# A change to a kernel

A Trainium2 kernel in Tile for eight cores. Each change is traced through the code before it is run; then its result is given, and at the end why.

## The inputs

From the reference program:

~~~python
D_MODEL = 1024
BATCH = 1
SEQ = 512
DEPTH = 2
HEAD_DIM = 64
ROPE_THETA = 10000.0
RMS_EPS = 1e-6
Q_BLOCK = 128
NEG_INF = -1e30
FORCE = 1e30
POOL_WINDOWS = (2, 4, 8, 16)
POOL_GROUPS = len(POOL_WINDOWS)
POOL_GROUP_DIM = D_MODEL // 16
POOL_DIM = POOL_GROUPS * POOL_GROUP_DIM
POOL_MAXW = max(POOL_WINDOWS)
NSA_HEADS = D_MODEL // 128
NSA_KV_GROUPS = 2
NSA_HPG = NSA_HEADS // NSA_KV_GROUPS
NSA_DIM = NSA_HEADS * HEAD_DIM
NSA_KV_DIM = NSA_KV_GROUPS * HEAD_DIM
CMP_BLOCK = 32
CMP_STRIDE = 16
CMP_HIDDEN = 256
SEL_BLOCK = 64
SEL_COUNT = 16
WINDOW = 512
MOBA_HEADS = 4
MOBA_DIM = MOBA_HEADS * HEAD_DIM
MOBA_BLOCK = 256
MOBA_TOPK = 3
D_FF = ((8 * D_MODEL + 3 * 256 - 1) // (3 * 256)) * 256
IN_SIZES = (POOL_DIM, NSA_DIM, 6 * NSA_KV_DIM, 3 * NSA_HEADS, 3 * MOBA_DIM, 3 * D_MODEL)
IN_COLS = sum(IN_SIZES)
kernel_name = "hybrid_pool_nsa_moba_block"
_drawn_inputs = setup_float32
def setup_float32(seed: int = 0) -> dict:
    key = jax.random.key(0)
    ks = jax.random.split(key, 20)
    f32 = jnp.float32
    def nrm(k, shape, s):
        return jax.random.normal(k, shape, f32) * s
    return {
        "x": nrm(ks[0], (BATCH, SEQ, D_MODEL), 1.0),
        "attn_norm": 1.0 + nrm(ks[1], (DEPTH, D_MODEL), 0.05),
        "w_in": nrm(ks[2], (DEPTH, D_MODEL, IN_COLS), D_MODEL ** -0.5),
        "b_in": nrm(ks[3], (DEPTH, IN_COLS), 0.02),
        "pool_w": nrm(ks[4], (DEPTH, POOL_GROUPS, POOL_GROUP_DIM, POOL_GROUP_DIM), POOL_GROUP_DIM ** -0.5),
        "pool_scale": 1.0 + nrm(ks[5], (DEPTH, POOL_DIM), 0.05),
        "cmp_pos": nrm(ks[6], (DEPTH, 2, CMP_BLOCK, HEAD_DIM), 0.1),
        "cmp_w1": nrm(ks[7], (DEPTH, 2, CMP_BLOCK * HEAD_DIM, CMP_HIDDEN), (CMP_BLOCK * HEAD_DIM) ** -0.5),
        "cmp_b1": nrm(ks[8], (DEPTH, 2, CMP_HIDDEN), 0.02),
        "cmp_w2": nrm(ks[9], (DEPTH, 2, CMP_HIDDEN, HEAD_DIM), CMP_HIDDEN ** -0.5),
        "cmp_b2": nrm(ks[10], (DEPTH, 2, HEAD_DIM), 0.02),
        "w_br_pool": nrm(ks[11], (DEPTH, POOL_DIM, D_MODEL), POOL_DIM ** -0.5),
        "w_br_nsa": nrm(ks[12], (DEPTH, NSA_DIM, D_MODEL), NSA_DIM ** -0.5),
        "w_br_moba": nrm(ks[13], (DEPTH, MOBA_DIM, D_MODEL), MOBA_DIM ** -0.5),
        "w_out": nrm(ks[14], (DEPTH, D_MODEL, D_MODEL), D_MODEL ** -0.5),
        "ffn_norm": 1.0 + nrm(ks[15], (DEPTH, D_MODEL), 0.05),
        "w_gate": nrm(ks[16], (DEPTH, D_MODEL, D_FF), D_MODEL ** -0.5),
        "w_up": nrm(ks[17], (DEPTH, D_MODEL, D_FF), D_MODEL ** -0.5),
        "w_down": nrm(ks[18], (DEPTH, D_FF, D_MODEL), D_FF ** -0.5),
        "final_norm": 1.0 + nrm(ks[19], (D_MODEL,), 0.05),
    }
def setup_float32(seed=0):
    import zlib
    import numpy as np
    out = dict(_drawn_inputs(seed))
    spreads = {}
    factors = {'cmp_pos': 2.688, 'cmp_b1': 8.0, 'cmp_b2': 7.329}
    for name, (base, spread) in spreads.items():
        noise = np.random.default_rng([zlib.crc32(name.encode()), seed]).standard_normal(out[name].shape)
        drawn = base * np.exp(spread * noise) if base else spread * noise
        out[name] = __import__('jax').numpy.asarray(drawn.astype(out[name].dtype))
    for name, factor in factors.items():
        out[name] = (out[name] * factor).astype(out[name].dtype)
    return out
def setup_inputs():
    return {k: jnp.asarray(v).astype(jnp.bfloat16) for k, v in setup_float32(0).items()}
~~~

## The kernel

This version passes the check below. Parts that the changes do not touch are left out, as marked.

~~~python
import numpy as np
import ml_dtypes
import concourse.bass as bass
import concourse.tile as tile
from concourse import mybir
BF = mybir.dt.bfloat16
F32 = mybir.dt.float32
ACT = mybir.ActivationFunctionType
ALU = mybir.AluOpType
AX = mybir.AxisListType
GROUPS = [list(range(8))]
S = 512
H = 256
D = 1024
FF = (128, 128, 96)
NEG = -1e30
EPS = 1e-6
C8 = ("core_a", "core_b", "hbm")
def input_shard_spec():
    return {
        "pool_w": (None, ("core_a", "core_b"), None, "hbm"),
        "pool_scale": (None, C8),
        "cmp_pos": (None, "core_b", None, None),
        "cmp_w1": (None, "core_b", None, "hbm"),
        "cmp_b1": (None, "core_b", "hbm"),
        "cmp_w2": (None, "core_b", "hbm", None),
        "cmp_b2": (None, "core_b", None),
        "w_br_pool": (None, None, C8),
        "w_br_nsa": (None, None, C8),
        "w_br_moba": (None, None, C8),
        "w_out": (None, None, C8),
        "ffn_norm": (None, C8),
# ... lines 33 to 38 stand in the diff
    return [4 + c, 24 + m, 16 + g, 28 + m, 20 + g, 12 + 2 * b + g, 18 + g, m, 22 + g, 32 + m]
def _tables():
    bf = ml_dtypes.bfloat16
    q = np.arange(128)
    ident = np.eye(128, dtype=np.float32)
    causal = np.where(q[None, :] <= q[:, None], 0.0, NEG)
    tok = np.arange(S).reshape(4, 128)
# ... lines 46 to 48 left out
    valid = (q >= 31).astype(np.float32).reshape(128, 1)
    inv = (10000.0 ** (-np.arange(0, 64, 2, dtype=np.float32) / 64.0)).astype(np.float32)
    ang = np.arange(S, dtype=np.float32)[:, None] * inv[None, :]
# ... lines 52 to 57 left out
    static = np.concatenate([ident, causal, cmpmask, base, valid, valid], 1).astype(np.float32).astype(bf)
    per_core = []
    for c in range(8):
# ... lines 61 to 72 left out
        hot = np.zeros((128, 16), np.float32)
        for i, row in enumerate(_bias_rows(c)):
            if i < 9:
                hot[row, i] = 1.0
            else:
                hot[row, 14 + c % 2] = 1.0
        hot[c, 10] = 1.0
        for i in range(3):
            hot[8 * i + c, 11 + i] = 1.0
        per_core.append(np.concatenate([cm, first, rest, prev, sel, hot], 1))
    return static, np.stack(per_core).astype(np.float32).astype(bf)
def kernel(tc, ins, outs):
# ... lines 85 to 88 left out
    def pool(name, bufs, space=None):
        p = tc.tile_pool(name=name, bufs=bufs, **({"space": space} if space else {}))
        pools.append(p)
        return p.__enter__()
    cp = pool("const", 1)
    wp = pool("weights", 1)
    wk = pool("work", 2)
    PS = bass.MemoryType.PSUM
    ps_mm = pool("ps_mm", 3, PS)
    ps_s = pool("ps_s", 2, PS)
    ps_t = pool("ps_t", 2, PS)
    ps_o = pool("ps_o", 1, PS)
    pid = nc.sync.partition_id()
    pida = nc.scalar.partition_id()
    x = ins["x"]
    w_in = ins["w_in"]
    b_in = ins["b_in"]
    CB = [cp.tile([64, 8, 15 + h], F32, name=f"cb{h}") for h in range(2)]
    A8 = [cp.tile([128, 2, H], BF, name=f"a8_{h}") for h in range(2)]
    B8 = [cp.tile([128, 4, H], BF, name=f"b8_{h}") for h in range(2)]
    C8b = [cp.tile([128, 2, H], BF, name=f"c8_{h}") for h in range(2)]
    M8 = [cp.tile([128, 8, H], BF, name=f"m8_{h}") for h in range(2)]
    X8 = [cp.tile([128, 8, H], BF, name=f"x8_{h}") for h in range(2)]
# ... lines 112 to 120 stand in the diff
    cst = cp.tile([128, 898], BF, name="cst")
    nc.scalar.dma_start(out=cst[:], in_=tab_static[:])
    ident = cst[:, 0:128]
    causal = cst[:, 128:256]
    cmpmask = cst[:, 256:384].rearrange("p (t n) -> p t n", n=32)
    base = cst[:, 384:896].rearrange("p (c t d) -> p c t d", c=2, t=4)
    valid = cst[:, 896:897]
    gT0 = cp.tile([128, 8], BF, name="gT0")
    nc.scalar.dma_start(out=gT0[:], in_=ins["attn_norm"][0, :].rearrange("(p j) -> p j", j=8))
    csc = cp.tile([128, 928], BF, name="csc")
    nc.scalar.dma_start(out=csc[:], in_=tab_core[bass.ds(pida, 1)].rearrange("o p f -> (o p) f"))
    base_c = csc[:, 0:512].rearrange("p (c t d) -> p c t d", c=2, t=4)
# ... lines 133 to 138 stand in the diff
    def t_slices(p):
        g = p // 4
        m = p // 2
        b = (p // 2) % 2
# ... lines 143 to 168 stand in the diff
    BGR = wp.tile([24, 2, 128], BF, name="bgr")
    BNR = wp.tile([8, 6], BF, name="bnr")
    ANR = wp.tile([8, 128], BF, name="anr")
    def load_bias(eng):
        eng.dma_start(out=BR[0:24], in_=b_in[:, 0:1536].rearrange("l (r c) -> r l c", c=64))
        eng.dma_start(out=BR[24:36], in_=b_in[:, 1560:2328].rearrange("l (r c) -> r l c", c=64))
        eng.dma_start(out=BNR[:].rearrange("p (l c) -> p l c", l=2), in_=b_in[:, 1536:1560].rearrange("l (r c) -> r l c", c=3))
        eng.dma_start(out=BGR[:], in_=b_in[:, 2328:5400].rearrange("l (r c) -> r l c", c=128))
# ... lines 177 to 188 stand in the diff
            nc.tensor.matmul(pc[:, 64:96], lhsT=hot[0:36, 15:16], rhs=BR[:, l, 32:64], start=False, stop=True)
            nc.tensor.matmul(pc[:, 96:99], lhsT=hot[0:8, 10:11], rhs=BNR[:, 3 * l : 3 * l + 3], start=True, stop=True)
            nc.scalar.copy(BTT[0:1, l, 512:611], pc[:])
        pg = ps_mm.tile([128, 7], F32, name="mm", tag="mm")
        for l in range(2):
            nc.tensor.matmul(pg[:, 3 * l : 3 * l + 3], lhsT=BGR[:, l, :], rhs=hot[0:24, 11:14], start=True, stop=True)
        nc.tensor.matmul(pg[:, 6:7], lhsT=ANR[:], rhs=hot[0:8, 10:11], start=True, stop=True)
        bgf = wp.tile([128, 7], F32, name="bgf")
        nc.vector.tensor_scalar(out=bgf[:, 0:6], in0=pg[:, 0:6], scalar1=0.5, scalar2=None, op0=ALU.mult)
        nc.vector.tensor_copy(bgf[:, 6:7], pg[:, 6:7])
        for l in range(2):
            BT.append(BTT[:, l, :])
            BG.append(bgf[:, 3 * l : 3 * l + 3])
        return bgf[:, 6:7]
    def load_gates(l, eng, p):
        wg = wp.tile([128, 8, 384], BF, name=f"wg{l}")
        for i in range(3):
            eng.dma_start(
                out=wg[:, :, i * 128 : i * 128 + 128],
                in_=w_in[l, :, bass.ds(2328 + i * 1024 + p * 128, 128)].rearrange("(p k) c -> p k c", k=8),
            )
# ... lines 210 to 217 stand in the diff
        eng.dma_start(out=w2[:, :, 0:64], in_=ins["cmp_w2"][:, 0].rearrange("l p c -> p l c"))
        pos = wp.tile([32, 2, 64], BF, name="pos")
        eng.dma_start(out=pos[:], in_=ins["cmp_pos"][:, 0].rearrange("l p c -> p l c"))
# ... lines 221 to 238 stand in the diff
            PW.append(pw[:, l, :])
            B1.append(sf[:, l : l + 1])
            B2.append(sf[0:64, 2 + l : 3 + l])
            PSC.append(sf[0:32, 4 + l : 5 + l])
            GF.append(sf[:, 6 + l : 7 + l])
    def load_br(l, eng):
        for lst, key, j in ((WA, "w_br_pool", 2), (WC, "w_br_moba", 2), (WB, "w_br_nsa", 4), (WO, "w_out", 8)):
            w = wp.tile([128, j, 128], BF, name=f"{key}{l}")
            eng.dma_start(out=w[:], in_=ins[key][l].rearrange("(p j) c -> p j c", j=j))
            lst.append(w)
    def load_ffn(l, eng):
        for lst, key in ((WGA, "w_gate"), (WUP, "w_up")):
            w = wp.tile([128, 8, 352], BF, name=f"{key}{l}", tag=("wga" if key == "w_gate" else "wup") + str(l))
            eng.dma_start(out=w[:], in_=ins[key][l].rearrange("(p j) c -> p j c", j=8))
            lst.append(w)
        wd = wp.tile([128, 22, 128], BF, name=f"w_down{l}")
        rows = ins["w_down"][l].rearrange("(c r) f -> c r f", c=8)
        for c in range(8):
            o = wd[16 * c : 16 * c + 16]
            eng.dma_start(
                out=o[:, 0:16, :].rearrange("a (q j) f -> a q (j f)", q=2),
                in_=rows[c, 0:256, :].rearrange("(q a j) f -> a q (j f)", q=2, j=8),
            )
            eng.dma_start(
                out=o[:, 16:22, :].rearrange("a j f -> a (j f)"),
# ... lines 264 to 288 stand in the diff
        if slot < 2:
            nc.scalar.mul(o, base, 0.125)
        else:
            nc.scalar.copy(o, base_c if slot == 5 else base)
    mhalf = cp.tile([128, 2], F32, name="mhalf")
    nc.vector.memset(mhalf[:], -0.5)
    onesm = cp.tile([128, 128], BF, name="onesm")
    nc.vector.memset(onesm[:], 1.0)
    ones8 = cp.tile([128, 1], BF, name="ones8")
    nc.vector.memset(ones8[:], 1.0 / D)
    half = cp.tile([128, 128], BF, name="half")
    nc.vector.tensor_scalar(out=half[:], in0=ident, scalar1=0.5, scalar2=None, op0=ALU.mult)
    idle = cp.tile([128, 256], BF, name="idle")
    nc.vector.memset(idle[:], 0.0)
    def warm(p, n):
        for _ in range(n):
            nc.tensor.matmul(p[:, 0:256], lhsT=idle[:, 0:128], rhs=idle[:], start=True, stop=True)
    xres = cp.tile([128, S], F32, name="xres")
    parity = {"std": 0, "rot": 0, "p0": 0, "vc": 0}
    def zeroed(shape, name):
        t = cp.tile(shape, BF, name=name)
# ... lines 310 to 315 left out
    QZ = zeroed([128, S], "qz")
    MZ = zeroed([128, S], "mz")
    KQ = cp.tile([128, 2, S], BF, name="kq")
    CL = cp.tile([64, S], BF, name="cl")
    V = zeroed([128, 4, 320], "v")
    TH = cp.tile([128, 4, 4], F32, name="th")
    nc.vector.memset(TH[:], 1.0)
    KC = zeroed([128, 2, 128], "kc")
    hT = {}
    def stats_cols(ms):
        rc = wk.tile([128, 2], F32, name="rc")
        nc.gpsimd.tensor_tensor(out=rc[:], in0=ms[:], in1=mhalf[:], op=ALU.pow)
        return ms, rc
    def stats_rows(st):
        ms, rc = st
        rch = wk.tile([128, 2], F32, name="rch")
        nc.vector.tensor_scalar(out=rch[:], in0=rc[:], scalar1=0.5, scalar2=None, op0=ALU.mult)
        k = parity["std"] = parity["std"] ^ 1
        nc.vector.tensor_tensor(out=SCP[k][:, :, 0], in0=ms[:], in1=rc[:], op=ALU.mult)
        pr = ps_s.tile([128, H], F32, name="sc", tag="sc")
# ... lines 336 to 340 left out
    def stats_spread(st):
        ms, rc = st
        pb = ps_s.tile([128, H], F32, name="sc", tag="sc")
        for i in range(2):
            dr = wk.tile([128, 128], BF, name="dr")
            nc.vector.tensor_scalar(out=dr[:], in0=ident, scalar1=rc[:, i : i + 1], scalar2=None, op0=ALU.mult)
            nc.tensor.matmul(pb[:, i * 128 : i * 128 + 128], lhsT=onesm[:], rhs=dr[:], start=True, stop=True)
        rb = wk.tile([128, H], BF, name="rb")
        nc.scalar.copy(rb[:], pb[:])
        return rb
    def first_norm(h):
        ht = wk.tile([128, 8, H], BF, name="ht", tag="ht")
        ms = wk.tile([128, 2], F32, name="ms")
        ss = wk.tile([128, 2], F32, name="ss")
        for tt in (2 * h, 2 * h + 1):
            i = tt % 2
            junk = wk.tile([128, D], BF, name="junk", bufs=1)
            nc.scalar.activation(junk[:], xt[h][:, i, :], ACT.Square, accum_out=ss[:, i : i + 1])
            pt = ps_t.tile([128, 8, 128], BF, name="pt", tag="pt")
            xv = xt[h][:, i, :].rearrange("p (f j) -> p j f", j=8)
            for j in range(8):
                nc.tensor.transpose(pt[:, j, :], xv[:, j, :], ident)
            nc.vector.tensor_tensor(
                out=ht[:, :, i * 128 : i * 128 + 128],
                in0=pt[:],
                in1=gT0[:].unsqueeze(2).to_broadcast([128, 8, 128]),
                op=ALU.mult,
            )
        nc.vector.tensor_scalar(out=ms[:], in0=ss[:], scalar1=1.0 / D, scalar2=EPS, op0=ALU.mult, op1=ALU.add)
        return ht[:], stats_cols(ms)
    def residual():
        pt = ps_t.tile([128, 4, 128], BF, name="pt", tag="pt")
        for tt in range(4):
            nc.tensor.transpose(pt[:, tt, :], xo[:, tt, :], ident)
        nc.scalar.copy(xres[:].rearrange("p (t f) -> p t f", t=4), pt[:])
    def next_norm(h):
        pc = ps_s.tile([128, 2], F32, name="sc", tag="sc")
        for i in range(2):
            nc.tensor.matmul(pc[:, i : i + 1], lhsT=S8[h][:, i * 128 : i * 128 + 128], rhs=ones8[:], start=True, stop=True)
        ms = wk.tile([128, 2], F32, name="ms")
        nc.vector.tensor_scalar(out=ms[:], in0=pc[:], scalar1=EPS, scalar2=None, op0=ALU.add)
        return stats_cols(ms)
    norms = {}
    def project(l, h):
        ht, st = first_norm(h) if l == 0 else (X8[h][:], None)
        rows = None
        for tt in (2 * h, 2 * h + 1):
            if l == 0 or tt % 2:
                yield
            sl = slice((tt % 2) * 128, (tt % 2) * 128 + 128)
# ... lines 391 to 402 stand in the diff
            for p, lo, hi in parts:
                nc.tensor.matmul(p[:], lhsT=std[:, sl], rhs=BT[l][:, lo:hi], start=False, stop=True)
            if tt % 2:
                norms[h] = (ht, stats_spread(st))
            t1 = wk.tile([128, 384], BF, name="t1")
            i = tt % 2
            rs = rc[:, i : i + 1]
            nc.vector.scalar_tensor_tensor(out=t1[:], in0=p1[:], scalar=rs, in1=rope[:, 0, tt, :], op0=ALU.mult, op1=ALU.mult)
            t2 = wk.tile([128, 384], BF, name="t2")
            pv = p1[:].rearrange("p (h two d) -> p h two d", two=2, d=32)
            tv = t2[:].rearrange("p (h two d) -> p h two d", two=2, d=32)
            rv = rope[:, 1, tt, :].rearrange("p (h two d) -> p h two d", two=2, d=32)
            for a in range(2):
                nc.vector.scalar_tensor_tensor(
                    out=tv[:, :, a, :], in0=pv[:, :, 1 - a, :], scalar=rs, in1=rv[:, :, a, :], op0=ALU.mult, op1=ALU.mult
# ... lines 418 to 420 left out
            nc.vector.tensor_tensor(out=r[:, 0:384], in0=t1[:], in1=t2[:], op=ALU.add)
            nc.scalar.activation(V[:, tt, 0:224], p2[:, 0:224], ACT.Copy, scale=rs)
            nc.scalar.activation(TH[:, tt, 0:3], p2[:, 224:227], ACT.Tanh, scale=rch[:, i : i + 1])
            rot[tt] = r
        yield
    rot = {}
    def transposes(l, h):
        for tt in (2 * h, 2 * h + 1):
            r = rot[tt]
            gl = slice(tt * 128, tt * 128 + 128)
            pt = ps_t.tile([128, 4, 128], BF, name="pt", tag="pt")
            for i in range(3):
                nc.tensor.transpose(pt[:, i, :], r[:, i * 128 : i * 128 + 128], ident)
            nc.tensor.transpose(pt[:, 3, :], r[:, 320:448], ident)
            nc.scalar.copy(QZ[0:64, gl], pt[0:64, 0, :])
            nc.vector.tensor_copy(KQ[:, :, gl], pt[:, 1:3, :])
            nc.vector.tensor_copy(MZ[64:128, gl], pt[64:128, 0, :])
            nc.scalar.copy(CL[:, gl], pt[0:64, 3, :])
            yield
    def compress(l, h):
# ... lines 441 to 447 left out
        for rows, src in ((slice(0, 64), span_lo), (slice(64, 128), span_up)):
            nc.vector.tensor_tensor(
                out=f[rows], in0=src, in1=posT[rows].unsqueeze(2).to_broadcast([64, 16, nb]), op=ALU.add
            )
        pz = ps_s.tile([128, nb], F32, name="sc", tag="sc")
# ... lines 453 to 455 left out
        nc.vector.tensor_scalar(out=z[:], in0=pz[:], scalar1=B1[l], scalar2=None, op0=ALU.add)
        z2 = wk.tile([128, nb], F32, name="z2", tag="z2")
        nc.vector.tensor_tensor(out=z2[:], in0=z[:], in1=z[:], op=ALU.mult)
        z3 = wk.tile([128, nb], F32, name="z3", tag="z3")
        nc.vector.tensor_scalar(out=z3[:], in0=z2[:], scalar1=0.044715, scalar2=1.0, op0=ALU.mult, op1=ALU.add)
        z4 = wk.tile([128, nb], F32, name="z4", tag="z4")
        nc.vector.tensor_tensor(out=z4[:], in0=z3[:], in1=z[:], op=ALU.mult)
        zt = wk.tile([128, nb], F32, name="zt", tag="zt")
        nc.scalar.activation(zt[:], z4[:], ACT.Tanh, scale=0.7978845608028654)
        hid = wk.tile([128, nb], BF, name="hid", tag="hid")
        nc.vector.scalar_tensor_tensor(out=hid[:], in0=zt[:], scalar=1.0, in1=z[:], op0=ALU.add, op1=ALU.mult)
        yield
        po = ps_s.tile([128, nb], F32, name="sc", tag="sc")
        nc.tensor.matmul(po[:], lhsT=W2[l], rhs=hid[:], start=True, stop=True)
        co = wk.tile([64, nb], F32, name="co", tag=f"co{h}")
        nc.vector.tensor_scalar(out=co[:], in0=po[0:64], scalar1=0.5, scalar2=B2[l], op0=ALU.mult, op1=ALU.add)
        send([(CB[h][:], co[:], "R p f -> S p R f", None)], [CB[h][:]])
        yield
# ... lines 474 to 480 stand in the diff
                nc.tensor.matmul(p[:], lhsT=WG[l][:, j, i * 128 : i * 128 + 128], rhs=ht[:, j, :], start=(j == 0), stop=(j == 7))
            gs = wk.tile([128, H], BF, name="gs")
            nc.vector.tensor_tensor(out=gs[:], in0=p[:], in1=rb[:], op=ALU.mult)
            th = wk.tile([128, H], BF, name=f"gth{i}")
# ... lines 485 to 494 stand in the diff
            o = pd[:, i * 128 : i * 128 + 128]
            nc.tensor.matmul(o, lhsT=V[:, tt, 64:192], rhs=poolm[:, 0 if tt == 0 else 1, :], start=True, stop=(tt == 0))
            if tt:
# ... lines 498 to 508 stand in the diff
        if flip[0]:
            nc.scalar.copy(o, i)
        else:
            nc.vector.tensor_copy(o, i)
    def cmp_keys(l, h):
        nb = 15 + h
        tmp = wk.tile([64, 2, 8, nb], F32, name="ctmp", tag="ctmp")
        nc.vector.tensor_tensor(
            out=tmp[:],
            in0=CB[h][:].unsqueeze(1).to_broadcast([64, 2, 8, nb]),
            in1=cmpsel.unsqueeze(3).to_broadcast([64, 2, 8, nb]),
            op=ALU.mult,
        )
        with nc.allow_low_precision("compressed keys and values are bf16 operands"):
            nc.vector.tensor_reduce(
                out=KC[0:64, :, (0 if h == 0 else 15) : 15 + 16 * h],
                in_=tmp[:].rearrange("p s r n -> p s n r"),
                axis=AX.X,
                op=ALU.add,
            )
        nn = 15 + 16 * h
        pvc = ps_t.tile([128, 128], BF, name="pt", tag="pt")
# ... lines 531 to 542 stand in the diff
        ol = slice((qt % 2) * 128, (qt % 2) * 128 + 128)
# ... lines 544 to 550 stand in the diff
            k_ = KC[:, 0, 0:nn] if b == 0 else KQ[:, 1 if b == 2 else 0, 0:w]
            nc.tensor.matmul(sc[:], lhsT=q_, rhs=k_, start=True, stop=False)
            if b == 0:
                nc.tensor.matmul(sc[:], lhsT=ident, rhs=cmpmask[:, qt, 0:nn], start=False, stop=True)
            else:
                nc.tensor.matmul(sc[:, w - 128 : w], lhsT=ident, rhs=causal, start=False, stop=True)
            nc.vector.tensor_reduce(out=m4[:, b : b + 1], in_=sc[:], axis=AX.X, op=ALU.max, negate=True)
# ... lines 558 to 571 stand in the diff
            dg = wk.tile([128, 128], BF, name="dg", tag=f"dg{b}")
            nc.vector.tensor_scalar(out=dg[:], in0=half[:], scalar1=c4[:, b : b + 1], scalar2=None, op0=ALU.mult)
            if b == 0:
                pt = ps_t.tile([128, 128], F32, name="pt", tag="pt")
                nc.tensor.matmul(pt[:], lhsT=probs[0][:], rhs=dg[:], start=True, stop=True)
                pT = wk.tile([128, 128], BF, name="pT0")
                evac(pT[:], pt[:])
            else:
                pt = ps_t.tile([128, max(nk, 2), 128], F32, name="pt", tag="pt")
                if b == 3:
                    warm(pt[:].rearrange("p k c -> p (k c)"), 4)
                for k in range(nk):
                    nc.tensor.matmul(pt[:, k, :], lhsT=probs[b][:, k * 128 : k * 128 + 128], rhs=dg[:], start=True, stop=True)
                pT = wk.tile([128, nk, 128], BF, name="pT", tag=f"pT{b}")
                evac(pT[:], pt[:, 0:nk, :])
            turned[b] = pT
        def gather(b):
            pT = turned[b]
            if b == 0:
                nc.tensor.matmul(po[:, 0, :], lhsT=pay[h, "vc"][:], rhs=pT[:], start=False, stop=True)
                return
            for k in range(nk):
                if b == 3:
                    nc.tensor.matmul(po[:, 1, :], lhsT=V[:, k, 192:320], rhs=pT[:, k, :], start=(k == 0), stop=(k == nk - 1))
                else:
                    vs = V[:, k, 128 * (b - 1) : 128 * b]
                    nc.tensor.matmul(po[:, 0, :], lhsT=vs, rhs=pT[:, k, :], start=(b == 1 and k == 0), stop=False)
        turn(3)
# ... lines 600 to 622 stand in the diff
        ts = []
        for i, (w, buf, n) in enumerate(((WA, A8, 2), (WB, B8, 4), (WC, C8b, 2))):
            p = ps_mm.tile([128, H], F32, name="mm", tag="mm")
            for j in range(n):
                nc.tensor.matmul(p[:], lhsT=w[l][:, j, :], rhs=buf[h][:, j, :], start=(j == 0), stop=(j == n - 1))
            t = wk.tile([128, H], BF, name=f"mg{i}")
            nc.vector.scalar_tensor_tensor(out=t[:], in0=ths[i][:], scalar=1.0, in1=p[:], op0=ALU.add, op1=ALU.mult)
            ts.append(t)
        u = wk.tile([128, H], BF, name="mgu")
        nc.vector.tensor_tensor(out=u[:], in0=ts[0][:], in1=ts[2][:], op=ALU.add)
        m = wk.tile([128, H], BF, name="mgp")
        nc.vector.tensor_tensor(out=m[:], in0=u[:], in1=ts[1][:], op=ALU.add)
        send([(M8[h][:], m[:], "R (a j) f -> S (R a) j f", {"j": 8})], [M8[h][:]])
        yield
    def add_residual(h, p):
        xs = xres[:, h * H : h * H + H]
        nc.vector.scalar_tensor_tensor(out=xs, in0=p[:], scalar=0.5, in1=xs, op0=ALU.mult, op1=ALU.add)
        return xs
    def send_x(h, xs, g):
        xg = wk.tile([128, H], BF, name="xg")
        nc.vector.tensor_scalar(out=xg[:], in0=xs, scalar1=g, scalar2=None, op0=ALU.mult)
        sq = wk.tile([128, H], BF, name="sq")
        nc.scalar.activation(sq[:], xs, ACT.Square)
        yield
        pq = ps_s.tile([128, H], F32, name="sc", tag="sc")
        nc.tensor.matmul(pq[:], lhsT=onesm[:], rhs=sq[:], start=True, stop=True)
        st = wk.tile([1, H], BF, name="st")
        nc.vector.tensor_copy(st[:], pq[0:1])
        send(
            [
                (X8[h][:], xg[:], "R (a j) f -> S (R a) j f", {"j": 8}),
                (S8[h][0:8], st[:], "R p f -> S (R p) f", None),
            ],
            [X8[h][:], S8[h][:]],
        )
    def out_proj(l, h):
        p = ps_mm.tile([128, H], F32, name="mm", tag="mm")
        for j in range(8):
            nc.tensor.matmul(p[:], lhsT=WO[l][:, j, :], rhs=M8[h][:, j, :], start=(j == 0), stop=(j == 7))
        yield from send_x(h, add_residual(h, p), GF[l])
        yield
    def ffn_up(l, h):
        ht = X8[h][:]
        st = rb = None
        for q, m in enumerate(FF):
            pg = ps_mm.tile([128, H], F32, name="mm", tag="mm")
            pu = ps_mm.tile([128, H], F32, name="mm", tag="mm")
            for p, w in ((pg, WGA), (pu, WUP)):
                for j in range(8):
# ... lines 672 to 677 stand in the diff
            nc.vector.tensor_tensor(out=gs[0:m, :], in0=pg[0:m, :], in1=rb[0:m, :], op=ALU.mult)
            th = wk.tile([128, H], BF, name="fth")
            nc.scalar.activation(th[0:m, :], gs[0:m, :], ACT.Tanh, scale=0.5)
            us = wk.tile([128, H], BF, name="fu")
            nc.vector.tensor_tensor(out=us[0:m, :], in0=pu[0:m, :], in1=rb[0:m, :], op=ALU.mult)
            w = wk.tile([128, H], BF, name="fw")
            nc.vector.tensor_tensor(out=w[0:m, :], in0=us[0:m, :], in1=gs[0:m, :], op=ALU.mult)
            md = wk.tile([128, H], BF, name="fm", tag=f"fm{q}")
            nc.vector.scalar_tensor_tensor(out=md[0:m, :], in0=th[0:m, :], scalar=1.0, in1=w[0:m, :], op0=ALU.add, op1=ALU.mult)
            send([(MD[h][q][:], md[0:m, :], "R (a j) f -> S (R a) j f", {"j": m // 16})], [MD[h][q][:]])
            yield
    def ffn_down(l, h):
        p = ps_mm.tile([128, H], F32, name="mm", tag="mm")
        i = 0
        for q, m in enumerate(FF):
            for j in range(m // 16):
                nc.tensor.matmul(p[:], lhsT=WDN[l][:, i, :], rhs=MD[h][q][:, j, :], start=(i == 0), stop=(i == 21))
                i += 1
            if q < 2:
                yield
        xs = add_residual(h, p)
        if l == 0:
            yield from send_x(h, xs, g1)
        else:
            final_send(h, xs)
# ... lines 703 to 731 stand in the diff
        nc.tensor.transpose(pt[:], POSB[l], ident[0:32, 0:32])
        p = wp.tile([128, 16], BF, name=f"post{l}")
        v = pt[:].rearrange("p (j two) -> p two j", two=2)
# ... lines 735 to 741 stand in the diff
            sem = cc.sems[state["i"]]
            state["i"] += 1
            total = 0
            for dst, src, pat, sizes in items:
                total += cc.remote_dma_broadcast_einops(dst, src, remote_sem=sem, repeat=pat, sizes=sizes)
            cc.wait_inc(sem, total, acquire=acquire)
        g1 = None
        def first_extras():
            nonlocal g1
# ... lines 751 to 756 stand in the diff
        def positions(l):
            make_pos(l)
            yield
# ... lines 760 to 776 stand in the diff
            if name not in made:
                kind, l = name[0], int(name[-1])
                which = name[1] if len(name) == 3 else ""
                if kind == "S":
                    made[name] = attend(l, "ABCD".index(which))
                elif name == "X0":
# ... lines 783 to 799 stand in the diff
    for p in reversed(pools):
        p.__exit__(None, None, None)
~~~

## The check

Each version is built for the chip and then run in the instruction-level simulator with its race detector on. The run must end, and the outputs must be finite and agree with the reference within bounds. A version can fail by a data race, a semaphore race, a deadlock, NaN or inf, wrong values, a read of memory that it has not written, or a refusal by the build. The simulator fills memory that was never written with NaN and refuses most reads of bytes that still belong to an earlier tile. Tile gives a tile its slot at its first write; tiles of one tag take their slots in the order in which the code first writes them, while other ready work may be reordered; a deadlock over slots is found when the kernel is built. The race detector takes semaphore waits and drains, with what follows from them, as order. Queue order serves between TensorE's matmuls and transposes, except in the row-tile case below; on another engine it does not order a compute instruction's write after an earlier compute instruction's read, whatever the distance. It also counts as data races, when nothing orders them, two engines on one PSUM bank and 32-partition quadrant, reads included; two matmuls from different row tiles of one tiling mode into one bank and quadrant; and two Pool instructions in which different Q7 cores both read or both write the same 16 partitions, the cores being counted from each operand's start partition. A wait on an engine's compute instruction covers its earlier compute instructions. Most reads of SBUF or PSUM bytes last written under another tensor's name are refused, padding included.

## Change 1, to the kernel above

~~~diff
--- before.py
+++ after.py
@@ -33,6 +33,7 @@
         "w_gate": (None, None, C8),
         "w_up": (None, None, C8),
         "w_down": (None, None, C8),
+        "final_norm": (C8,),
     }
 def _bias_rows(c):
     g, m, b = c // 4, c // 2, (c // 2) % 2
@@ -112,9 +113,10 @@
     S8 = [cp.tile([128, H], BF, name=f"s8_{h}") for h in range(2)]
     MD = [[cp.tile([128, m // 16, H], BF, name=f"md{q}_{h}") for q, m in enumerate(FF)] for h in range(2)]
     FIN = M8
+    SF = [cp.tile([128, 8, 2], F32, name=f"sfin{h}") for h in range(2)]
     for h in range(2):
         nc.vector.memset(S8[h][:], 0.0)
-    shared = [t[:] for t in CB + A8 + B8 + C8b + M8 + X8 + S8 + MD[0] + MD[1]]
+    shared = [t[:] for t in CB + SF + A8 + B8 + C8b + M8 + X8 + S8 + MD[0] + MD[1]]
     xt = [wp.tile([128, 2, D], BF, name=f"xt{h}", tag=("wga1", "wup1")[h])[:] for h in range(2)]
     xr3 = x.rearrange("b (t p) d -> (b p) t d", p=128)
     nc.sync.dma_start(out=xt[0], in_=xr3[:, 0:2, :])
@@ -133,6 +135,7 @@
     poolm = csc[:, 512:896].rearrange("p (c t) -> p c t", c=3)
     hot = csc[:, 912:928]
     cmpsel = csc[0:64, 896:912].rearrange("p (s r) -> p s r", s=2)
+    pay = {}
     WT, WG, BT, BG = [], [], [], []
     WA, WB, WC, WO, WGA, WUP, WDN = [], [], [], [], [], [], []
     W1, W2, POSB, B1, B2, PW, PSC, GF = [], [], [], [], [], [], [], []
@@ -143,26 +146,29 @@
         return [
             (0, 1, 256 + p * 64, 0, 64),
             (2, 2, 1024 + g * 64, 256, 64),
+            (5, 1, 768 + b * 128 + g * 64, 0, 64),
             (1, 2, 1560 + m * 64, 256, 64),
-            (5, 1, 768 + b * 128 + g * 64, 0, 64),
             (6, 2, 1152 + g * 64, 256, 64),
             (7, 1, m * 64, 0, 64),
             (9, 1, 2072 + p * 32, 0, 32),
             (9.5, 1, 1536 + p * 3, 0, 3),
         ]
-    def load_t(l, engs, p):
-        wt = wp.tile([128, 8, 612], BF, name=f"wt{l}", tag="wt")
-        k = 0
+    def load_t(l, eng, p):
+        wa = wp.tile([128, 8, 384], BF, name=f"wta{l}", tag="wta")
+        wb = wp.tile([128, 8, 228], BF, name=f"wtb{l}", tag="wtb")
+        WT.append((wa, wb))
         for slot, cnt, src, stride, n in t_slices(p):
             for i in range(cnt):
                 d = int(slot * 64) + 128 * i
-                eng = engs[k % len(engs)]
-                k += 1
+                w = wa if d < 384 else wb
+                d = d % 384
+                if l:
+                    nc.vector.memset(w[:, 0, d : d + 1], 0.0)
                 eng.dma_start(
-                    out=wt[:, :, d : d + n],
+                    out=w[:, :, d : d + n],
                     in_=w_in[l, :, bass.ds(src + stride * i, n)].rearrange("(p k) c -> p k c", k=8),
                 )
-        WT.append(wt)
+                yield
     BTT = wp.tile([128, 2, 612], BF, name="btt")
     nc.vector.memset(BTT[:], 0.0)
     BR = wp.tile([36, 2, 64], BF, name="br")
@@ -177,12 +183,14 @@
         eng.dma_start(out=ANR[:], in_=ins["attn_norm"][1, :].rearrange("(r c) -> r c", c=128))
     def make_bias():
         for l in range(2):
-            pb = ps_mm.tile([1, 512], F32, name="mm", tag="mm")
+            pb = ps_mm.tile([128, 512], F32, name="mm", tag="mm")
+            if l == 0:
+                warm(pb, 14)
             for i in range(8):
                 nc.tensor.matmul(
-                    pb[:, i * 64 : i * 64 + 64], lhsT=hot[0:36, i : i + 1], rhs=BR[:, l, :], start=True, stop=True
+                    pb[0:1, i * 64 : i * 64 + 64], lhsT=hot[0:36, i : i + 1], rhs=BR[:, l, :], start=True, stop=True
                 )
-            nc.scalar.copy(BTT[0:1, l, 0:512], pb[:])
+            nc.scalar.copy(BTT[0:1, l, 0:512], pb[0:1])
             pc = ps_mm.tile([1, 99], F32, name="mm", tag="mm")
             nc.tensor.matmul(pc[:, 0:64], lhsT=hot[0:36, 8:9], rhs=BR[:, l, :], start=True, stop=True)
             nc.tensor.matmul(pc[:, 64:96], lhsT=hot[0:36, 14:15], rhs=BR[:, l, 0:32], start=True, stop=False)
@@ -210,8 +218,13 @@
         WG.append(wg)
     def load_w1(l, eng):
         w1 = wp.tile([128, 16, 128], BF, name=f"w1_{l}", tag="w1")
-        eng.dma_start(out=w1[:], in_=ins["cmp_w1"][l, 0].rearrange("(j p) h -> p j h", p=128))
+        src = ins["cmp_w1"][l, 0].rearrange("(j p) h -> p j h", p=128)
         W1.append(w1)
+        for j in range(0, 16, 4):
+            if l:
+                nc.vector.memset(w1[:, j, 0:1], 0.0)
+            eng.dma_start(out=w1[:, j : j + 4, :], in_=src[:, j : j + 4, :])
+            yield
     def load_small(eng):
         w2 = wp.tile([128, 2, 128], BF, name="w2")
         nc.vector.memset(w2[:], 0.0)
@@ -221,18 +234,20 @@
         pw = wp.tile([128, 2, 128], BF, name="pw")
         nc.vector.memset(pw[:], 0.0)
         eng.dma_start(out=pw[0:64, :, 0:32], in_=ins["pool_w"][:, 0].rearrange("l p c -> p l c"))
-        sm = wp.tile([128, 8], BF, name="sm")
+        sm = wp.tile([128, 9], BF, name="sm")
         eng.dma_start(out=sm[:, 0:2], in_=ins["cmp_b1"][:, 0].rearrange("l p -> p l"))
         eng.dma_start(out=sm[0:64, 2:4], in_=ins["cmp_b2"][:, 0].rearrange("l p -> p l"))
         eng.dma_start(out=sm[0:32, 4:6], in_=ins["pool_scale"].rearrange("l p -> p l"))
         eng.dma_start(out=sm[:, 6:8], in_=ins["ffn_norm"].rearrange("l p -> p l"))
+        eng.dma_start(out=sm[:, 8:9], in_=ins["final_norm"][:].unsqueeze(1))
         return w2, pos, pw, sm
     def make_small(w2, pos, pw, sm):
-        sf = wp.tile([128, 8], F32, name="sf")
+        sf = wp.tile([128, 9], F32, name="sf")
         nc.vector.tensor_copy(sf[:, 0:2], sm[:, 0:2])
         nc.vector.tensor_scalar(out=sf[0:64, 2:4], in0=sm[0:64, 2:4], scalar1=0.5, scalar2=None, op0=ALU.mult)
         nc.vector.tensor_copy(sf[0:32, 4:6], sm[0:32, 4:6])
-        nc.vector.tensor_copy(sf[:, 6:8], sm[:, 6:8])
+        nc.vector.tensor_copy(sf[:, 6:9], sm[:, 6:9])
+        pay["fn"] = sf[:, 8:9]
         for l in range(2):
             W2.append(w2[:, l, :])
             POSB.append(pos[:, l, :])
@@ -264,25 +279,23 @@
                 in_=rows[c, 256:352, :].rearrange("(a j) f -> a (j f)", j=6),
             )
         WDN.append(wd)
-    load_t(0, [nc.sync], pid)
+    for _ in load_t(0, nc.sync, pid):
+        pass
     load_bias(nc.gpsimd)
     small = load_small(nc.gpsimd)
     nc.sync.dma_start(out=xt[1], in_=xr3[:, 2:4, :])
+    for _ in load_w1(0, nc.sync):
+        pass
+    load_gates(0, nc.sync, pid)
     xo = cp.tile([128, 4, 128], BF, name="xo")
     nc.sync.dma_start(
         out=xo[:], in_=x[0, :, bass.ds(pid * 128, 128)].rearrange("(t p) c -> p t c", p=128)
     )
-    load_w1(0, nc.sync)
-    load_gates(0, nc.sync, pid)
     load_br(0, nc.sync)
     load_ffn(0, nc.sync)
-    load_t(1, [nc.sync], pid)
-    load_w1(1, nc.sync)
     load_gates(1, nc.sync, pid)
     load_br(1, nc.sync)
     load_ffn(1, nc.sync)
-    fn = cp.tile([128, D], BF, name="fn")
-    nc.sync.dma_start(out=fn[:], in_=ins["final_norm"][:].partition_broadcast(128))
     rope = cp.tile([128, 2, 4, 384], BF, name="rope")
     for slot in range(6):
         o = rope[:, :, :, slot * 64 : slot * 64 + 64]
@@ -391,12 +404,14 @@
             p1 = ps_mm.tile([128, 384], F32, name="mm", tag="mm")
             p2 = ps_mm.tile([128, 227], F32, name="mm", tag="mm")
             parts = ((p1, 0, 384), (p2, 384, 611))
-            for p, lo, hi in parts:
+            if l == 0 and tt == 0:
+                warm(p1, 6)
+            for p, w in ((p1, WT[l][0][:]), (p2, WT[l][1][:, :, 0:227])):
                 for j in range(8):
-                    nc.tensor.matmul(p[:], lhsT=ht[:, j, sl], rhs=WT[l][:, j, lo:hi], start=(j == 0), stop=False)
-                    if st is None and j == 3:
+                    nc.tensor.matmul(p[:], lhsT=ht[:, j, sl], rhs=w[:, j, :], start=(j == 0), stop=False)
+                    if st is None and j == 0:
                         st = next_norm(h)
-                    if rows is None and p is p2 and j == 3:
+                    if rows is None and p is p2 and j == 5:
                         rows = stats_rows(st)
             rch, std = rows
             rc = st[1]
@@ -474,7 +489,7 @@
     gate = {}
     def gates(l, h):
         ht, rb = norms[h]
-        ths = []
+        ths = gate[h] = []
         for i in range(3):
             p = ps_mm.tile([128, H], F32, name="mm", tag="mm")
             for j in range(8):
@@ -485,10 +500,6 @@
             nc.scalar.activation(th[:], gs[:], ACT.Tanh, bias=BG[l][:, i : i + 1], scale=0.5)
             ths.append(th)
             yield
-        gate[h] = ths
-        pay[h, "a"] = pool_mix(l, h)
-        yield
-    pay = {}
     def pool_mix(l, h):
         pd = ps_s.tile([128, H], F32, name="sc", tag="sc")
         for i, tt in enumerate((2 * h, 2 * h + 1)):
@@ -498,11 +509,13 @@
                 nc.tensor.matmul(o, lhsT=V[:, tt - 1, 64:192], rhs=poolm[:, 2, :], start=False, stop=True)
         d = wk.tile([128, H], BF, name="d")
         nc.scalar.copy(d[:], pd[:])
+        yield
         py = ps_s.tile([128, H], F32, name="sc", tag="sc")
         nc.tensor.matmul(py[:], lhsT=PW[l], rhs=d[:], start=True, stop=True)
         a = wk.tile([32, H], BF, name="apay")
         nc.vector.tensor_scalar(out=a[:], in0=py[0:32], scalar1=PSC[l], scalar2=None, op0=ALU.mult)
-        return a
+        send([(A8[h][:], a[:], "R (a j) f -> S (R a) j f", {"j": 2})], [A8[h][:]])
+        yield
     flip = [0]
     def evac(o, i):
         flip[0] ^= 1
@@ -531,12 +544,13 @@
         nc.tensor.transpose(pvc[:], KC[:, 1, :], ident)
         vc = VC[h]
         nc.scalar.copy(vc[0:nn, 0:64], pvc[0:nn, 0:64])
-        pay[h, "b"] = wk.tile([64, H], BF, name="bpay")
-        pay[h, "c"] = wk.tile([32, H], BF, name="cpay")
         pay[h, "vc"] = vc
         yield
     def attend(l, qt):
         h = qt // 2
+        if qt % 2 == 0:
+            pay[h, "b"] = wk.tile([64, H], BF, name="bpay")
+            pay[h, "c"] = wk.tile([32, H], BF, name="cpay")
         nn = 15 + 16 * h
         nk = qt + 1
         qs = slice(qt * 128, qt * 128 + 128)
@@ -544,7 +558,7 @@
         m4 = wk.tile([128, 4], F32, name="m4")
         s4 = wk.tile([128, 4], F32, name="s4")
         probs = [None] * 4
-        for b in (1, 2, 3, 0):
+        def scores(b):
             w = nn if b == 0 else nk * 128
             sc = ps_s.tile([128, w], F32, name="sc", tag="sc")
             q_ = MZ[:, qs] if b == 3 else QZ[:, qs]
@@ -558,14 +572,19 @@
             pr = PR0[qt % 2] if b == 0 else wk.tile([128, w], BF, name="pr", tag=f"pr{b}")
             nc.scalar.activation(pr[:, 0:w], sc[:], ACT.Exp, bias=m4[:, b : b + 1], accum_out=s4[:, b : b + 1])
             probs[b] = pr
-            if b != 1:
-                yield
+        scores(1)
+        scores(2)
+        yield
+        scores(3)
+        yield
         r4 = wk.tile([128, 4], F32, name="r4")
-        nc.vector.reciprocal(r4[:], s4[:])
         c4 = wk.tile([128, 4], F32, name="c4")
-        nc.vector.scalar_tensor_tensor(out=c4[:], in0=TH[:, qt, :], scalar=1.0, in1=r4[:], op0=ALU.add, op1=ALU.mult)
-        if qt == 0:
-            nc.vector.tensor_tensor(out=c4[:, 0:1], in0=c4[:, 0:1], in1=valid, op=ALU.mult)
+        def coef(a, b):
+            nc.vector.reciprocal(r4[:, a:b], s4[:, a:b])
+            nc.vector.scalar_tensor_tensor(
+                out=c4[:, a:b], in0=TH[:, qt, a:b], scalar=1.0, in1=r4[:, a:b], op0=ALU.add, op1=ALU.mult
+            )
+        coef(1, 4)
         po = ps_o.tile([128, 2, 128], F32, name="po", tag="po")
         turned = {}
         def turn(b):
@@ -600,23 +619,24 @@
         turn(1)
         yield
         gather(3)
+        nc.scalar.copy(pay[h, "c"][:, ol], po[0:32, 1, :])
+        if qt % 2:
+            send([(C8b[h][:], pay[h, "c"][:], "R (a j) f -> S (R a) j f", {"j": 2})], [C8b[h][:]])
         turn(2)
+        yield
+        scores(0)
+        yield
         gather(1)
+        coef(0, 1)
+        if qt == 0:
+            nc.vector.tensor_tensor(out=c4[:, 0:1], in0=c4[:, 0:1], in1=valid, op=ALU.mult)
         turn(0)
         yield
         gather(2)
         gather(0)
         nc.vector.tensor_copy(pay[h, "b"][:, ol], po[0:64, 0, :])
-        nc.scalar.copy(pay[h, "c"][:, ol], po[0:32, 1, :])
         if qt % 2:
-            send(
-                [
-                    (A8[h][:], pay[h, "a"][:], "R (a j) f -> S (R a) j f", {"j": 2}),
-                    (C8b[h][:], pay[h, "c"][:], "R (a j) f -> S (R a) j f", {"j": 2}),
-                    (B8[h][:], pay[h, "b"][:], "R (a j) f -> S (R a) j f", {"j": 4}),
-                ],
-                [A8[h][:], B8[h][:], C8b[h][:]],
-            )
+            send([(B8[h][:], pay[h, "b"][:], "R (a j) f -> S (R a) j f", {"j": 4})], [B8[h][:]])
         yield
     def merge(l, h):
         ths = gate[h]
@@ -672,6 +692,8 @@
                     nc.tensor.matmul(p[0:m, :], lhsT=w[l][:, j, 128 * q : 128 * q + m], rhs=ht[:, j, :], start=(j == 0), stop=(j == 7))
                     if st is None and j == 3:
                         st = next_norm(h)
+                if w is WGA:
+                    yield
             if rb is None:
                 rb = stats_spread(st)
             gs = wk.tile([128, H], BF, name="fg")
@@ -703,29 +725,39 @@
         yield
     def final_send(h, xs):
         xb = wk.tile([128, H], BF, name="xb")
-        nc.vector.tensor_copy(xb[:], xs)
+        nc.vector.tensor_scalar(out=xb[:], in0=xs, scalar1=pay["fn"], scalar2=None, op0=ALU.mult)
+        sq = wk.tile([128, H], BF, name="sq")
+        nc.scalar.activation(sq[:], xs, ACT.Square)
         pt = ps_t.tile([128, 2, 128], BF, name="pt", tag="pt")
         for i in range(2):
             nc.tensor.transpose(pt[:, i, :], xb[:, i * 128 : i * 128 + 128], ident)
         fp = wk.tile([128, H], BF, name="fp")
-        nc.scalar.copy(fp[:].rearrange("p (t f) -> p t f", t=2), pt[:])
-        send([(FIN[h][:], fp[:], "R p f -> S p R f", None)], [FIN[h][:]])
+        nc.vector.tensor_copy(fp[:].rearrange("p (t f) -> p t f", t=2), pt[:])
+        pc = ps_s.tile([128, 2], F32, name="sc", tag="sc")
+        for i in range(2):
+            nc.tensor.matmul(pc[:, i : i + 1], lhsT=sq[:, i * 128 : i * 128 + 128], rhs=ones8[:], start=True, stop=True)
+        st = wk.tile([128, 2], F32, name="fst")
+        nc.scalar.copy(st[:], pc[:])
+        send(
+            [(SF[h][:], st[:], "R p f -> S p R f", None), (FIN[h][:], fp[:], "R p f -> S p R f", None)],
+            [FIN[h][:], SF[h][:]],
+        )
     def final(h):
+        ms = wk.tile([128, 2], F32, name="ms")
+        nc.vector.tensor_reduce(out=ms[:], in_=SF[h][:].rearrange("p r t -> p t r"), axis=AX.X, op=ALU.add)
+        m2 = wk.tile([128, 2], F32, name="m2")
+        nc.vector.tensor_scalar(out=m2[:], in0=ms[:], scalar1=EPS, scalar2=None, op0=ALU.add)
+        _, rc = stats_cols(m2)
         for i in range(2):
             tt = 2 * h + i
             v = FIN[h][:, :, i * 128 : i * 128 + 128]
-            junk = wk.tile([128, 8, 128], BF, name="junk2", tag="junk", bufs=1)
-            ss = wk.tile([128, 1], F32, name="ss1")
-            nc.scalar.activation(junk[:], v, ACT.Square, accum_out=ss[:])
-            r0 = wk.tile([128, 1], F32, name="r0")
-            nc.vector.tensor_scalar(out=r0[:], in0=ss[:], scalar1=1.0 / D, scalar2=EPS, op0=ALU.mult, op1=ALU.add)
-            r1 = wk.tile([128, 1], F32, name="r1")
-            nc.gpsimd.tensor_tensor(out=r1[:], in0=r0[:], in1=mhalf[:, 0:1], op=ALU.pow)
             y = wk.tile([128, 8, 128], BF, name="y", tag="ht")
-            nc.vector.scalar_tensor_tensor(
-                out=y[:], in0=v, scalar=r1[:], in1=fn[:].rearrange("p (r f) -> p r f", r=8), op0=ALU.mult, op1=ALU.mult
-            )
-            nc.sync.dma_start(out=out[0, tt * 128 : tt * 128 + 128, :].rearrange("p (r f) -> p r f", r=8), in_=y[:])
+            if i:
+                nc.scalar.activation(y[:], v, ACT.Copy, scale=rc[:, i : i + 1])
+            else:
+                nc.vector.tensor_scalar(out=y[:], in0=v, scalar1=rc[:, i : i + 1], scalar2=None, op0=ALU.mult)
+            eng = nc.scalar if i else nc.sync
+            eng.dma_start(out=out[0, tt * 128 : tt * 128 + 128, :].rearrange("p (r f) -> p r f", r=8), in_=y[:])
     POST = []
     def make_pos(l):
         pt = ps_t.tile([64, 32], BF, name="pt", tag="pt")
@@ -735,7 +767,7 @@
         nc.vector.tensor_copy(p[0:64, :], v[:, 0, :])
         nc.vector.tensor_copy(p[64:128, :], v[:, 1, :])
         POST.append(p)
-    nsem = 34
+    nsem = 44
     state = {"i": 0}
     with tc.collective(replica_groups=GROUPS, shared_outs=shared, sems=nsem) as cc:
         def send(items, acquire):
@@ -751,6 +783,9 @@
             g1 = make_bias()
             make_small(*small)
             yield
+        def later():
+            yield from load_t(1, nc.sync, pid)
+            yield from load_w1(1, nc.sync)
         def rest():
             residual()
             yield
@@ -760,17 +795,21 @@
         def finish(h):
             final(h)
             yield
+        early = [
+            "TA X TA TA OP RA TB RA SA GA CA SA GA SB CA GA PA SB PA Y TB",
+            "TA TA DB0 OP RA DB0 DB0 RA SA GA DB0 CA SA GA SB CA GA PA SB PA TB",
+        ]
+        tail = (
+            "TB L SA L RB SA KA GB SA SB L SA RB L SA SB L SB GB L SC SB L SB CB SC L GB SD L CB PB SC L SD PB L MA SC "
+            "L KB SC SD L SC SD L SC OA SD L SD OA SD UA UA UA MB UA UA UA DA OB DA OB DA"
+        )
+        late = [" DA UB UB UB UB UB UB", " UB UB UB UB UB UB FA DB DB DB FB"]
         order = [
-            "TA0 X0 TA0 TA0 OP0 RA0 TB0 RA0 SA0 GA0 CA0 SA0 GA0 CA0 SB0 GA0 GA0 TB0 SB0 KA0 SA0 TB0 SA0 SB0 RB0 SA0 SA0 "
-            "SB0 RB0 SC0 SB0 SB0 CB0 GB0 SC0 CB0 SD0 Y0 GB0 MA0 GB0 SD0 GB0 KB0 SC0 SC0 OA0 SC0 SD0 OA0 SC0 SD0 SD0 SD0 "
-            "UA0 UA0 MB0 UA0 DA0 OB0 DA0 OB0 DA0 DA0 UB0 UB0 UB0",
-            "TA1 TA1 DB0 OP1 RA1 DB0 DB0 RA1 SA1 DB0 GA1 CA1 SA1 GA1 CA1 SB1 GA1 GA1 TB1 SB1 KA1 SA1 TB1 SA1 SB1 RB1 SA1 SA1 "
-            "SB1 RB1 SC1 SB1 SB1 CB1 GB1 SC1 CB1 SD1 GB1 MA1 GB1 SD1 GB1 KB1 SC1 SC1 OA1 SC1 SD1 OA1 SC1 SD1 SD1 SD1 "
-            "UA1 UA1 MB1 UA1 DA1 OB1 DA1 OB1 DA1 UB1 UB1 UB1 FA1 DB1 DB1 DB1 FB1",
+            [t if t[-1] == "0" else t + str(l) for t in (early[l] + " " + tail + late[l]).split() if l == 0 or t != "L"] for l in range(2)
         ]
         made = {}
         stages = {
-            "T": project, "R": transposes, "C": compress, "G": gates, "K": cmp_keys,
+            "T": project, "P": pool_mix, "R": transposes, "C": compress, "G": gates, "K": cmp_keys,
             "M": merge, "O": out_proj, "U": ffn_up, "D": ffn_down,
         }
         def step(name):
@@ -783,17 +822,19 @@
                     made[name] = first_extras()
                 elif name == "Y0":
                     made[name] = rest()
+                elif name == "L0":
+                    made[name] = later()
                 elif kind == "O" and which == "P":
                     made[name] = positions(l)
                 elif kind == "F":
                     made[name] = finish("AB".index(which))
                 else:
                     made[name] = stages[kind](l, "AB".index(which))
-            next(made[name])
+            assert next(made[name], 'done') is None, name
         ET = mybir.EngineType
         with tc.manual_schedule(engines={ET.PE, ET.Pool}):
             for names in order:
-                for name in names.split():
+                for name in names:
                     step(name)
         for name, g in made.items():
             assert next(g, "done") == "done", name
~~~

### Trace

1. Hunks in order.
   - Shard spec gains `final_norm`.
   - `SF` is [128,8,2] F32 per half, added to `shared`; `pay` is defined earlier.
   - `t_slices` is reordered. `wt` becomes `wta` (384 columns) and `wtb` (228), loaded by a generator, with memsets for layer 1.
   - `make_bias` widens `pb` and warms it.
   - `load_w1` becomes a generator of four pieces.
   - `sm`/`sf` grow to 9 columns, holding `final_norm`.
   - Loads on `nc.sync` are reordered; `fn` goes.
   - `project` reads the two weight tiles, warms `p1` and moves the stats.
   - `gates` loses `pool_mix`, which becomes stage P with its own send.
   - `cmp_keys` gives up `bpay` and `cpay` to `attend`.
   - `attend` moves branch 0 late, splits `coef`, and sends C and B apart.
   - `ffn_up` yields after the gate matmuls.
   - `final_send`/`final` send sums of squares.
   - `nsem` 34 to 44; the order strings are rewritten.

2. Are all columns of `wta`/`wtb` written? Slots 0, 2, 4, 5, 1, 3 give d = 0, 128, 256, 320, 64, 192, which cover 0..383. Slots 6, 8, 7, 9, 9.5 give 384, 512, 448, 576, 608, that is 0, 128, 64, 192 (32 wide) and 224 (3 wide) in `wtb`. The read is `0:227`, so column 227 is never touched.

3. `make_bias`: `warm(pb, 14)` writes 0:256 of all partitions. Then each matmul with start=True overwrites its own 64 columns in row 0, and the copy reads `pb[0:1]`, all 512 columns of which are written. In `project`, the first matmul into `p1` has start=True and clears the bank's bits, so the zeros do not matter.

4. `final`: `sf[:, 8]` is written from `sm[:, 8]`, which its DMA fills with 128 values. `pay["fn"]` is a [128,1] F32 scalar. The mean is formed by `ones8` = 1/D summed over 128 features per core, then over 8 cores by the reduce over r. EPS follows, then pow on Pool with both operands in SBUF. The final weight is applied before the transpose, per feature partition, as it should be. `SF` and `FIN` are both in the acquire list of the one send.

5. Semaphores: each layer and half sends compress, pool, C, B, merge, out, three ffn and one down or final, which is 10. Four such sets give 40, within 44.

6. Do the generator steps match the strings, given `assert next(...) is None`? `load_t` yields 1+2+1+2+2+1+1+1 = 11 and `load_w1` 4, so 15; `L` appears 15 times in the tail. T: 3 in layer 0 and 2 in layer 1, as listed. G 3, P 2, C 2, U 6, `DB0` 4: all agree. `attend` now yields 7 times, and SA, SB, SC and SD each occur 7 times, counting the two early SA and two early SB.

7. What each `attend` step holds:
   - Step 1: `scores(1)`, `scores(2)`.
   - Step 2: `scores(3)`.
   - Step 3: `coef(1, 4)`, the `po` tile() call, `turn(3)`, `turn(1)`.
   - Step 4: `gather(3)`, the first write of `po`, then the copy to `cpay` and `turn(2)`.
   - Step 5: `scores(0)`.
   - Step 6: `gather(1)`, `turn(0)`.
   - Step 7: `gather(2)`, `gather(0)`, and the vector copy of `po[0:64, 0, :]`.

   So `po` is live from step 4 to step 7. Keys: KA stands before SA5 and KB before SC5, so `KC` is ready for `scores(0)`.

8. Can two `po` tiles be live together? The pool is `ps_o = pool("ps_o", 1, PS)` with tag "po", so there is one slot; 3+2+2+1 pools already take all eight banks. The order of steps 4 and 7 has to be run by hand.
   - First pair: `SA`(3), `SA`(4), KA, `SA`(5), `SB`(3), `SA`(6), `SA`(7), `SB`(4), `SB`(5), `SC`(1), `SB`(6), `SB`(7). SB4 comes after SA7, so the slot is free in time.
   - Second pair: `CB SC`(2), `GB SD`(1), `PB SC`(3), `SD`(2), `MA SC`(4). Then `KB SC`(5) `SD`(3) `L SC`(6) `SD`(4) `L SC`(7) `OA SD`(5) `SD`(6) `OA SD`(7).

   SD4 stands between SC6 and SC7.

9. Follow that. SC's `po` took the only slot at SC4. SD4's first PE write is `gather(3)` into a new `po` tile, which needs the slot. Its release waits for every access of SC's `po`, and the last ones are SC7's `gather(2)`, `gather(0)` matmuls and the vector copy that follows them. The body runs under `tc.manual_schedule(engines={ET.PE, ET.Pool})`, which puts PE in code order, so SC7's matmuls stand behind SD4's `gather(3)`. Each waits for the other.

   Could PE put SC7 first? The printed manual schedule names PE, so the written order is what it gets. Did the earlier order have this? There `attend` had 6 steps with `po` first written in step 5, and SD's fourth to sixth steps all followed SC's sixth, so the two lives never overlapped. The new overlap comes from the new string.

10. Remaining places. Could the split C copy collide in the `po` bank? `nc.scalar.copy` of `po[0:32, 1, :]` follows `gather(3)`, and `gather(1)` writes the same bank two steps later; Tile serializes two engines on one bank of one tensor. `gather(1)` with start=True clears the bank's bits, but the group in `po[:, 1]` is already closed and its data stays. `c4` columns 1:4 and 0:1 are written before their `turn` reads. `m4`/`s4` have two slots: SC1 is the third user, and SA's last use is before it. `bpay` and `cpay` are written in both halves of columns before their sends.

11. The loads: `wta1` shares a single slot with `wta0`. Its first write is `L` number 1, which follows the last `TB` of layer 0 in the tail, so no PE read of `wta0` is still ahead in the code. The same holds for `w1`: the twelfth to fifteenth `L` come after both CB steps.

12. Weighing: values, counts, semaphores and coverage close. The one fault is the single `po` slot, asked for by SD4 while SC7 still has to write the earlier tile on the same in-order engine. It is certain under the printed order in both layers, and a slot deadlock is found at the build, before any simulated race or value. The forecast is a deadlock.

Verdict before the run: it deadlocks (chance of passing: 6 in 100).

### Result

The version deadlocked.

~~~text
concourse.bass_interp.DeadlockException: Deadlock detected!
Tile po_1106 (needed by I-1142, InstMatmult from kernel.py::614) is waiting for a slot of tag 'po' (without tag= or offset=, a tile's tag is its name) of pool 'ps_o' (bufs=1); all of that tag's slots are held by po_1016.
If the tiles on a line above must be live at the same time, raise bufs= for their tag or give some of them another tag.
Core 0, ins I-1143, InstMatmult from kernel.py::614 deadlocked waiting for instruction I-1142, InstMatmult from kernel.py::614 to start in instruction I-1143
Core 0, ins I-1144, InstMatmult from kernel.py::614 deadlocked waiting for instruction I-1143, InstMatmult from kernel.py::614 to start in instruction I-1144
Core 0, ins I-1146, InstTensorCopy from kernel.py::622 deadlocked waiting for instruction I-1145, InstMatmult from kernel.py::614 to complete in instruction I-1146
Core 0, ins I-1147, InstRemoteDMABroadcastHostgenTriggerAnt from kernel.py::778 deadlocked waiting for instruction I-1146, InstTensorCopy from kernel.py::622 to complete in instruction I-1147
Core 0, ins I-1148, InstRemoteWaitInc from kernel.py::779 deadlocked waiting for instruction I-1147, InstRemoteDMABroadcastHostgenTriggerAnt from kernel.py::778 to complete in instruction I-1148
Core 0, ins I-1152, InstMatmult from kernel.py::603 deadlocked waiting for instruction I-1145, InstMatmult from kernel.py::614 to start in instruction I-1152
Core 0, ins I-1153, InstMatmult from kernel.py::603 deadlocked waiting for instruction I-1152, InstMatmult from kernel.py::603 to start in instruction I-1153
Core 0, ins I-1154, InstMatmult from kernel.py::603 deadlocked waiting for instruction I-1153, InstMatmult from kernel.py::603 to start in instruction I-1154
Core 0, ins I-1154, InstMatmult from kernel.py::603
~~~

## Trying a fix

Steps 8 and 9 found this: po_1106 is SD4's tile, po_1016 SC's. I-1142 to I-1145 are SD4's four `gather(3)` matmuls at 614; I-1146 and I-1147 are its copy and C send. The cut message follows core 0 only. Moving SD4 behind SC7 keeps the one-bank `ps_o`.

~~~diff
--- before.py
+++ after.py
@@ -802,5 +802,5 @@
         tail = (
             "TB L SA L RB SA KA GB SA SB L SA RB L SA SB L SB GB L SC SB L SB CB SC L GB SD L CB PB SC L SD PB L MA SC "
-            "L KB SC SD L SC SD L SC OA SD L SD OA SD UA UA UA MB UA UA UA DA OB DA OB DA"
+            "L KB SC SD L SC L SC SD OA SD L SD OA SD UA UA UA MB UA UA UA DA OB DA OB DA"
         )
         late = [" DA UB UB UB UB UB UB", " UB UB UB UB UB UB FA DB DB DB FB"]
~~~

Each layer now runs SC4 to SC7 before SD4, so no two `po` lives overlap, and SB4 already follows SA7. The counts stay at seven per `attend` and fifteen `L`. SC and SD share two slots of `pT1` and `pT2`, which suffice. `pg` across MB leaves two `mm` slots that recycle. The unseen risks are a race in the split sends, or a value fault that the deadlock hid. Chance of passing: 80 in 100.

The patched version passed the check.

The run confirms that moving SD4 behind SC7 removes the deadlock, and that nothing the check can see lay behind it; the patched version was not run on a chip. The patch cures the fault and keeps every hunk of the change. It gives up SD4's place between SC6 and SC7 in the written order. The counts of `attend` and `L` steps are unchanged, and the printed order shows no other pair to mend.

## Why change 1 failed

The rule that decides the case is in the check's statement: a tile takes its slot at its first write, and tiles of one tag are first written in code order. `tc.manual_schedule(engines={ET.PE, ET.Pool})` adds that PE cannot run SC7's matmuls ahead of SD4's. Before the change the step order alone protected the one slot: SC's sixth and last step came before SD's fourth, and `po` was first written only in the fifth.

On a chip. The build stops while the instructions are being ordered, so no program exists and nothing reaches a chip.

The trace in hindsight. Steps 7 to 9 decided it: the `po` lifetime of steps 4 to 7, the order string run by hand, and SD4 before SC7 with one slot. The recounts agree: 7 `attend` steps, 15 `L` tokens, and 10 sends per layer and half, so 40 of 44 semaphores. The result settles the question in step 9 about PE order: I-1152, a `turn(2)` matmul into another tile, waits for I-1145 to start, so PE kept the written sequence. The message shows one occurrence, and that layer 1 would stop in the same way, as step 12 says, was not run alone: the patch changes the shared `tail`, so both layers were mended together. Step 11 relies on left-out `compress` lines for where `w1` is last read; the patched version passed with those loads as they stand.

To carry over. When a change lengthens the span from a tile's first write to its last access across generator steps, or moves those steps, run the step order by hand for the tiles of that tag. With `bufs=n`, a tile's first write needs the slot of an earlier tile once n are held. It deadlocks if, for every one of those n, the accesses that would free its slot stand behind that write on an engine kept in code order.
